# A change to a kernel

A Trainium2 kernel in raw Bass. Each change is traced through the code before it is run; then its result is given, and at the end why.

## The inputs

From the reference program:

~~~python
D_MODEL = 1024
BATCH = 1
SEQ = 512
DEPTH = 2
DEC_BATCH = 8
DEC_SEQ = 1
PAST_LEN = 4096
PAGE_SIZE = 128
N_EVEN = (DEPTH + 1) // 2
N_ODD = DEPTH // 2
GLA_HEADS = 4
GLA_DK = D_MODEL // 16
GLA_DV = D_MODEL // 8
GLA_K_WIDTH = GLA_HEADS * GLA_DK
GLA_V_WIDTH = GLA_HEADS * GLA_DV
GATE_RANK = 16
GATE_NORMALIZER = 16.0
POOL_WINDOWS = (2, 4, 8, 16)
POOL_GROUPS = len(POOL_WINDOWS)
POOL_WIDTH = D_MODEL // 2
POOL_GROUP_WIDTH = POOL_WIDTH // POOL_GROUPS
POOL_BUF = max(POOL_WINDOWS) - 1
EVEN_IN = 2 * GLA_K_WIDTH + 2 * GLA_V_WIDTH + GATE_RANK + POOL_WIDTH
RET_HEADS = 4
RET_DK = D_MODEL // RET_HEADS
RET_DV = 2 * RET_DK
RET_QK_WIDTH = RET_HEADS * RET_DK
RET_V_WIDTH = RET_HEADS * RET_DV
ODD_IN = 2 * RET_QK_WIDTH + 2 * RET_V_WIDTH
ROPE_BASE = 10000.0
D_FF = -(-8 * D_MODEL // (3 * 256)) * 256
CHUNK = 64
EPS = 1e-6
kernel_name = "hybrid_gla_pool_retnet_step"
_drawn_inputs = setup_inputs
def setup_inputs(seed: int = 0) -> dict:
    key = jax.random.key(seed)
    ks = jax.random.split(key, 24)
    f32 = jnp.float32
    def nrm(k, shape, scale):
        return jax.random.normal(k, shape, f32) * scale
    return {
        "x_prompt": nrm(ks[0], (BATCH, SEQ, D_MODEL), 1.0),
        "x_sample": nrm(ks[1], (DEC_BATCH, DEC_SEQ, D_MODEL), 1.0),
        "state_gla": nrm(ks[2], (N_EVEN, DEC_BATCH, GLA_HEADS, GLA_DK, GLA_DV), 0.5),
        "state_pool": nrm(ks[3], (N_EVEN, DEC_BATCH, POOL_BUF, POOL_WIDTH), 1.0),
        "state_ret": nrm(ks[4], (N_ODD, DEC_BATCH, RET_HEADS, RET_DK, RET_DV), 1.0),
        "norm_mix": 1.0 + nrm(ks[5], (DEPTH, D_MODEL), 0.02),
        "norm_ffn": 1.0 + nrm(ks[6], (DEPTH, D_MODEL), 0.02),
        "norm_final": 1.0 + nrm(ks[7], (D_MODEL,), 0.02),
        "w_in_even": nrm(ks[8], (N_EVEN, D_MODEL, EVEN_IN), D_MODEL ** -0.5),
        "w_gate_b": nrm(ks[9], (N_EVEN, GATE_RANK, GLA_K_WIDTH), GATE_RANK ** -0.5),
        "b_gate": nrm(ks[10], (N_EVEN, GLA_K_WIDTH), 0.1),
        "gla_gain": 1.0 + nrm(ks[11], (N_EVEN, GLA_DV), 0.02),
        "pool_w": nrm(ks[12], (N_EVEN, POOL_GROUPS, POOL_GROUP_WIDTH, POOL_GROUP_WIDTH),
                       POOL_GROUP_WIDTH ** -0.5),
        "pool_scale": 1.0 + nrm(ks[13], (N_EVEN, POOL_WIDTH), 0.02),
        "w_out_even": nrm(ks[14], (N_EVEN, GLA_V_WIDTH + POOL_WIDTH, D_MODEL),
                          (GLA_V_WIDTH + POOL_WIDTH) ** -0.5),
        "w_in_odd": nrm(ks[15], (N_ODD, D_MODEL, ODD_IN), D_MODEL ** -0.5),
        "w_out_odd": nrm(ks[16], (N_ODD, RET_V_WIDTH, D_MODEL), RET_V_WIDTH ** -0.5),
        "w_ffn_gate": nrm(ks[17], (DEPTH, D_MODEL, D_FF), D_MODEL ** -0.5),
        "w_ffn_up": nrm(ks[18], (DEPTH, D_MODEL, D_FF), D_MODEL ** -0.5),
        "w_ffn_down": nrm(ks[19], (DEPTH, D_FF, D_MODEL), D_FF ** -0.5),
    }
def setup_inputs(seed=0):
    import zlib
    import numpy as np
    out = dict(_drawn_inputs(seed))
    spreads = {}
    factors = {'norm_ffn': 2.875, 'norm_final': 2.864, 'gla_gain': 5.311, 'pool_scale': 3.709}
    for name, (base, spread) in spreads.items():
        noise = np.random.default_rng([zlib.crc32(name.encode()), seed]).standard_normal(out[name].shape)
        drawn = base * np.exp(spread * noise) if base else spread * noise
        out[name] = __import__('jax').numpy.asarray(drawn.astype(out[name].dtype))
    for name, factor in factors.items():
        out[name] = (out[name] * factor).astype(out[name].dtype)
    return out
~~~

## The kernel

This version passes the check below. Parts that the changes do not touch are left out, as marked.

~~~python
from contextlib import ExitStack
import numpy as np
import concourse.bass as bass
from concourse import mybir
F32 = mybir.dt.float32
F32R = mybir.dt.float32r
ACT = mybir.ActivationFunctionType
ALU = mybir.AluOpType
ds = bass.ds
P = 128
DM, KT = 1024, 8
NP_, NS, T = 512, 8, 520
HT = T // 2
BLK = NP_ // P
# ... lines 15 to 18 left out
HEADS = 4
# ... lines 20 to 36 left out
M_OI = M_D[0] + 8
# ... lines 38 to 43 left out
V_GAIN, V_GLA, V_PS, V_BG, V_KS, V_GM, V_N = 0, 40, 41, 45, 47, 63, 67
def build(nc, io):
# ... lines 46 to 53 left out
    whi = [fixed(f"whi{i}", [P, W_FULL], F32R) for i in range(2)]
    wlo = [fixed(f"wlo{i}", [P, W_FULL], F32R) for i in range(2)]
    x = fixed("x", [P, KT, T], F32)
    h = [fixed("h_hi", [P, KT, T], F32R), fixed("h_lo", [P, KT, T], F32R)]
# ... lines 58 to 63 stand in the diff
    vec = fixed("vec", [P, V_N], F32)
    eps = fixed("eps", [P, 8], F32)
    rt = fixed("rt", [P, 20], F32)
    rr = fixed("rr", [P, 20], F32)
# ... lines 68 to 103 left out
    o32, oh = region("o32", [P, 16, T], F32, 0)
# ... lines 105 to 109 left out
    PROB_OFF = o
# ... lines 111 to 117 left out
    sring, o = region("sring", [P, 4, 2, 512], F32, o)
    vs, o = region("vs", [64, 512], F32R, o)
    ks, o = region("ks", [P, 2, NS], F32, o)
    qs, o = region("qs", [P, 2, NS], F32, o)
    vsel, o = region("vsel", [P, NS], F32R, o)
    osel, o = region("osel", [P, P + NS], F32R, o)
    TAIL = 5632
    assert TAIL >= 1280 * 4 and TAIL + 2048 <= 4 * TB
    th, _ = region("th", [P, 512], F32R, PROB_OFF + TAIL)
    tl = at("tl", [P, 512], F32R, offset=RS_OFF)
    with ExitStack() as ctx:
        def sem(name):
            return ctx.enter_context(nc.semaphore(name))
        ps = [ctx.enter_context(nc.psum_tensor(f"ps{i}", [P, 2, 512], F32)) for i in range(2)]
        ax = [ctx.enter_context(nc.psum_tensor(f"ax{i}", [P, 512], F32)) for i in range(4)]
# ... lines 133 to 142 left out
        s_ms, s_rt, s_rr, s_bc, s_rstd = (sem("mean_square"), sem("rms"), sem("rms_inverted"),
# ... lines 144 to 164 left out
        r_pv, r_pvc, r_st, r_stc, r_sto = [sem(n) for n in (
# ... lines 166 to 171 left out
        r_vl, r_sel, r_ta, r_qs, r_th, r_tl, r_osr, r_ot, r_rc = [sem(n) for n in (
            "ret_dec_v_lo", "ret_selectors", "ret_dec_q0", "ret_dec_qsum", "ret_dec_sum_hi", "ret_dec_sum_lo",
            "ret_dec_o_rows", "ret_dec_o_turned", "ret_rstd_copied")]
        r_sq, r_acc, r_ms, r_rt, r_rr, r_bc = [sem(n) for n in (
            "ret_o_squared", "ret_squares", "ret_ms", "ret_rms", "ret_rms_inverted", "ret_rstd_spread")]
        r_sg, r_on, r_gd = sem("ret_silu"), sem("ret_normed"), sem("ret_gated")
# ... lines 178 to 183 left out
        def flat(t, i):
            return t[:, ds(i, 1), :].rearrange("p a n -> p (a n)")
# ... lines 186 to 196 left out
        def _(sp):
            def load(c, slot, src, idx, n):
# ... lines 199 to 201 left out
                sp.dma_start(raw[slot][:, 0:n],
                             src[ds(idx, 1)].rearrange("a p n -> p (a n)")).then_inc(s_raw[slot], 16)
# ... lines 204 to 213 left out
            for dst, name, s in ((ones, "ones", s_ones), (ident, "ident", s_id), (reset, "reset", s_reset),
                                 (wgb, "wgb", s_wgb), (gs, "gs", s_gsl), (poolw, "poolw", s_poolw),
                                 (pbuf, "pbuf", s_pbuf), (invc, "invc", s_invc)):
                sp.dma_start(dst[:], io[name]).then_inc(s, 16)
# ... lines 218 to 234 left out
            sp.wait_ge(r_sto, 16 * HEADS)
            for q in range(4):
                sp.wait_ge(r_so[q], 16 * HEADS * NS // 4)
        @block.scalar
        def _(act):
            def hi(c, slot, size, used):
# ... lines 241 to 243 left out
                act.activation(whi[slot][:, 0:size], raw[slot][:, 0:size], ACT.Copy).then_inc(s_whi, 1)
            def settled():
                act.sem_inc(s_astep, 1)
            def h_hi(n, m, ready):
                act.wait_ge(*ready)
                settled()
                act.activation(flat(h[0], m), flat(x, m), ACT.Copy, scale=gain(n, m)).then_inc(s_hhi, 1)
            def root(n):
# ... lines 252 to 254 left out
                act.activation(rstd[:, 0:NP_], ax[2][:], ACT.Copy)
                act.activation(rstd[:, NP_:T], ax[3][:, 72:72 + NS], ACT.Copy).then_inc(s_rstd, 1)
            act.wait_ge(s_wa, 16)
            act.activation(wa_hi[:], wa_raw[:], ACT.Copy).then_inc(s_wah, 1)
# ... lines 259 to 272 left out
            act.activation(et[:], et[:], ACT.Exp, scale=-1.0).then_inc(s_sp, 1)
# ... lines 274 to 277 left out
            act.activation(eb[:], et[:], ACT.Exp, scale=1.0 / 16).then_inc(s_eb, 1)
            act.activation(ex[:], et[:], ACT.Exp, scale=-1.0 / 16).then_inc(s_enb, 1)
            act.wait_ge(s_dl, 2)
            act.activation(ex[:, :, 0:NP_], ex[:, :, 0:NP_], ACT.Exp, scale=1.0 / 16).then_inc(s_edl, 1)
            e_hi(3)
            for b in range(BLK):
                act.wait_ge(s_vt, b + 1)
                act.activation(evtok[:, b, :], ax[b][:], ACT.Copy).then_inc(s_vtc, 1)
# ... lines 286 to 289 left out
            def pool_hi(q):
                act.wait_ge(s_mm, E_AT[f"p{q}"] + 1)
                act.activation(halves(op_hi, 4 + q), mt(E_AT[f"p{q}"]), ACT.Copy,
                               scale=vec[:, V_PS + q:V_PS + q + 1]).then_inc(s_ophi, 1)
            for q in range(4):
                act.wait_ge(s_at, q + 1)
                act.activation(att[:, q].rearrange("p b n -> p (b n)"), ax[q][:], ACT.Copy).then_inc(s_atc, 1)
            for q in range(2):
                act.wait_ge(s_kt, q + 1)
                act.activation(kdtok[:, 2 * q:2 * q + 2, :].rearrange("p b n -> p (b n)"), ax[q][:],
                               ACT.Copy).then_inc(s_ktc, 1)
# ... lines 301 to 303 left out
            act.activation(evs[:], ax[2][0:NS, :], ACT.Copy).then_inc(s_ktc, 1)
            pool_hi(1)
            e_hi(5)
            for name in E_ORDER[E_AT["g0"]:]:
# ... lines 308 to 311 left out
                if name == AFTER_O:
                    for k in range(HEADS):
                        act.wait_ge(s_o, k + 1)
                        act.activation(ev[:, k, 0:NP_], ax[k][:], ACT.Copy).then_inc(s_oc, 1)
                if name == AFTER_OD:
                    act.wait_ge(s_od, 1)
                    for r in range(2):
                        a = act.activation(ev[:, r:4:2, NP_:T], ax[r][:, 0:16].rearrange("p (i b) -> p i b", i=2), ACT.Copy)
# ... lines 320 to 322 left out
            act.activation(rt[:], ax[3][:, 64:84], ACT.Sqrt, bias=eps[:, 0:1], scale=8.0).then_inc(s_ort, 1)
            for q in range(HEADS):
                act.wait_ge(s_og, q + 1)
                act.activation(op_hi[:, q, :], tmp[q][:], ACT.Copy).then_inc(s_ophi, 1)
# ... lines 327 to 330 left out
            def ffn(l):
                c0, m0, d0, dm = C_F[l], M_F[l], C_D[l], M_D[l]
                nrm = 1 + 2 * l
                def pair(i, size, first=False):
                    for j in range(2):
                        n = 2 * i + j
                        g = FT * l + n
                        if first and j == 0:
# ... lines 339 to 341 left out
                        act.activation(t1[:], t0[:], ACT.Silu).then_inc(s_sg, 1)
# ... lines 343 to 345 left out
                        act.activation(flat(hid_hi, n), t3[:], ACT.Copy).then_inc(s_hidhi, 1)
                pair(0, W_FULL, first=True)
# ... lines 348 to 360 left out
            ffn(0)
            act.wait_ge(s_mm, M_OI)
            act.activation(vsel[:], ones[:, 8:16], ACT.Copy).then_inc(r_sel, 1)
            act.wait_ge(s_out, M_OI)
# ... lines 365 to 373 stand in the diff
                               ACT.Copy).then_inc(r_osc, 1)
            def finish_root(hp):
                act.wait_ge(r_ms, hp + 1)
                act.activation(rt[:, 0:5], ax[3][:, 64:69], ACT.Sqrt, bias=eps[:, 0:1], scale=2.0).then_inc(r_rt, 1)
            def finish_copy(hp):
                act.wait_ge(r_bc, hp + 1)
                act.activation(rs[:, 0:NP_], ax[2][:], ACT.Copy)
                act.activation(rs[:, NP_:T], ax[3][:, 72:72 + NS], ACT.Copy).then_inc(r_rc, 1)
            def decay(hh, b):
                n = 8 * hh + b
                act.wait_ge(r_in[b % 4], 16 * (2 * hh + b // 4 + 1))
                settled()
                act.activation(sring[:, b % 4].rearrange("p t n -> p (t n)"), sring[:, b % 4].rearrange("p t n -> p (t n)"),
# ... lines 387 to 397 stand in the diff
                def chunk(n):
                    hi(C_OI + 6 * hh + n + 2, n % 2, W_FULL, (s_mm, m0 + 2 * n + 2))
# ... lines 400 to 419 stand in the diff
                    act.wait_ge(r_z, 1)
                act.activation(vs[0:NS, :], ax[3][0:NS, :], ACT.Copy).then_inc(r_trc, 1)
                decay(hh, 0)
                decay(hh, 1)
                def silu(q):
                    act.wait_ge(s_out, m0 + 8 + q + 1)
                    if not first:
                        act.wait_ge(r_gd, 4 * hh)
                    act.activation(rg[:, q, :], tmp[q][:], ACT.Silu).then_inc(r_sg, 1)
# ... lines 429 to 439 stand in the diff
                    settled()
                    for b in range(2):
# ... lines 442 to 452 stand in the diff
                    settled()
                    act.activation(o32[:, ds(4 * hh + q, 1), 0:NP_].rearrange("p a n -> p (a n)"), ax[q % 2][:],
                                   ACT.Copy).then_inc(r_pvc, 1)
                def state(q):
# ... lines 457 to 495 stand in the diff
                out_hi(12 + q)
            with act.Fori(0, N_OO // 2) as i:
                for j in range(2):
# ... lines 499 to 504 left out
        def _(dve):
            def lo(c, slot, size):
                dve.wait_ge(s_whi, c + 1)
                dve.tensor_tensor(wlo[slot][:, 0:size], raw[slot][:, 0:size], whi[slot][:, 0:size].bitcast(F32),
                                  ALU.subtract).then_inc(s_wlo, 1)
            def h_lo(n, m):
                dve.wait_ge(s_hhi, 8 * n + m + 1)
                dve.scalar_tensor_tensor(out=flat(h[1], m), in0=flat(x, m), scalar=gain(n, m),
                                         in1=flat(h[0], m).bitcast(F32), op0=ALU.mult,
                                         op1=ALU.subtract).then_inc(s_hlo, 1)
# ... lines 515 to 517 left out
            def taken(m, par, out, other=None, op=ALU.mult):
# ... lines 519 to 521 left out
            dve.tensor_tensor(wa_lo[:], wa_raw[:], wa_hi[:].bitcast(F32), ALU.subtract).then_inc(s_wal, 1)
# ... lines 523 to 533 left out
            def z_tile(i):
                m = E_AT[f"z{i}"]
                dve.wait_ge(s_mm, m + 1)
                dve.tensor_scalar(halves(ex, i), mt(m), vec[:, V_BG + i:V_BG + i + 1], None, ALU.add).then_inc(s_out, 1)
# ... lines 538 to 541 left out
            for t in range(2):
                a = dve.tensor_tensor(a16[:, HT * t:HT * t + HT], ax[t][0:16, 0:HT], rstd[0:16, HT * t:HT * t + HT], ALU.mult)
# ... lines 544 to 554 left out
            dve.scalar_tensor_tensor(out=eb[:], in0=ex[:], scalar=0.0, in1=et[:], op0=ALU.min,
                                     op1=ALU.subtract).then_inc(s_la, 1)
            dve.wait_ge(s_la, 1)
            dve.wait_ge(s_reset, 16)
            for i in range(2):
                dve.tensor_tensor_scan(et[:, i, 0:NP_], reset[:], eb[:, i, 0:NP_], 0.0, ALU.mult, ALU.add).then_inc(s_b, 1)
# ... lines 561 to 564 left out
            dve.scalar_tensor_tensor(out=eq[:, :, 0:NP_], in0=eq[:, :, 0:NP_], scalar=0.125, in1=eb[:, :, 0:NP_],
                                     op0=ALU.mult, op1=ALU.mult).then_inc(s_qe, 1)
            dve.tensor_scalar(eq[:, :, NP_:T], eq[:, :, NP_:T], 0.125, None, ALU.mult).then_inc(s_qe, 1)
# ... lines 568 to 570 left out
            dve.tensor_tensor(ke[:, :, 0:NP_], ek[:, :, 0:NP_], ex[:, :, 0:NP_], ALU.mult).then_inc(s_ke, 1)
            dve.wait_ge(s_ke, 1)
            for i in range(2):
                dve.tensor_tensor(ex[:, i, 0:NP_].rearrange("p (c n) -> p c n", n=CH),
                                  et[:, i, CH - 1:NP_:CH].unsqueeze(2).to_broadcast([P, NCH, CH]),
                                  et[:, i, 0:NP_].rearrange("p (c n) -> p c n", n=CH), ALU.subtract).then_inc(s_dl, 1)
            e_take("v2", halves(ev, 2))
            dve.wait_ge(s_edl, 1)
            dve.tensor_tensor(ek[:, :, 0:NP_], ek[:, :, 0:NP_], ex[:, :, 0:NP_], ALU.mult).then_inc(s_kd, 1)
            dve.wait_ge(s_gsl, 16)
            dve.wait_ge(s_qe, 4)
            dve.tensor_tensor(gs[:].rearrange("p i b n -> p (i b) n"), gs[:].rearrange("p i b n -> p (i b) n"),
                              eas[:].rearrange("p i b -> p (i b)").unsqueeze(2).to_broadcast([P, 2 * NS, P]),
                              ALU.mult).then_inc(s_gsd, 1)
# ... lines 585 to 591 left out
            def pool_group(g):
                u, wdw = tmp[g % 2], 2 << g
                pooled = (rs, acc)[g % 2]
# ... lines 595 to 604 left out
                for lv in range(g + 1):
                    d, nxt = 1 << lv, (t2, t3)[lv % 2]
# ... lines 607 to 615 left out
                dve.scalar_tensor_tensor(out=pooled[:, NP_:T], in0=cur[:, 16:24], scalar=1.0 / wdw, in1=u[:, NP_:T],
                                         op0=ALU.mult, op1=ALU.subtract).then_inc(s_pm, 1)
# ... lines 618 to 636 left out
            for b in range(NS):
                dve.wait_ge(s_vb, b // 2 + 1)
                for i in range(2):
                    dve.scalar_tensor_tensor(out=gs[:, i, b, :],
                                             in0=ax[b // 2][:, 256 * (b % 2) + 128 * i:256 * (b % 2) + 128 * i + 128],
                                             scalar=ek[:, i, NP_ + b:NP_ + b + 1], in1=gs[:, i, b, :], op0=ALU.mult,
                                             op1=ALU.add).then_inc(s_dn, 1)
# ... lines 644 to 647 left out
            for c in range(NCH):
                for i in range(2):
# ... lines 650 to 652 left out
                    else:
                        dve.wait_ge(s_st, n - 1)
                        dve.scalar_tensor_tensor(out=states[:, i, c, :], in0=states[:, i, c - 1, :],
                                                 scalar=elast[:, i, c:c + 1], in1=u, op0=ALU.mult,
                                                 op1=ALU.add).then_inc(s_st, 1)
# ... lines 658 to 667 left out
            for q in range(HEADS):
                dve.wait_ge(s_obc, q + 1)
                dve.scalar_tensor_tensor(out=ev[:, q, 0:NP_], in0=ev[:, q, 0:NP_], scalar=vec[:, V_GLA:V_GLA + 1],
                                         in1=ax[q % 3][:], op0=ALU.mult, op1=ALU.mult)
                dve.scalar_tensor_tensor(out=ev[:, q, NP_:T], in0=ev[:, q, NP_:T], scalar=vec[:, V_GLA:V_GLA + 1],
                                         in1=ax[3][:, 96 + 8 * q:104 + 8 * q], op0=ALU.mult, op1=ALU.mult).then_inc(s_on, 1)
                dve.wait_ge(s_on, q + 1)
                dve.wait_ge(s_gs, q + 1)
                dve.tensor_tensor(tmp[q][:], ev[:, q, :], gsil[:, q, :], ALU.mult).then_inc(s_og, 1)
                dve.wait_ge(s_ophi, 5 + q)
                dve.tensor_tensor(op_lo[:, q, :], tmp[q][:], op_hi[:, q, :].bitcast(F32), ALU.subtract).then_inc(s_oplo, 1)
            def residual(m, par, row):
                taken(m, par, halves(x, row), halves(x, row), ALU.add)
# ... lines 681 to 686 left out
            def ffn(l):
                c0, m0, d0, dm = C_F[l], M_F[l], C_D[l], M_D[l]
                def pair(i, size, first=False):
                    for j in range(2):
                        n = 2 * i + j
                        g = FT * l + n
                        if first and j == 0:
# ... lines 694 to 697 left out
                            else:
                                for q in range(4):
                                    dve.wait_ge(r_so[q], 16 * HEADS * NS // 4)
                        want(dve, s_sg, g)
                        taken(m0 + 2 * n, m0 % 2, two(t0))
                        taken(m0 + 2 * n + 1, (m0 + 1) % 2, two(t2))
# ... lines 704 to 706 left out
                        dve.tensor_tensor(t3[:], t2[:], t1[:], ALU.mult).then_inc(s_hid, 1)
                        lo(c0 + n + 2, j, size)
                        dve.wait_ge(s_hidhi, g + 1)
                        dve.tensor_tensor(flat(hid_lo, n), t3[:], flat(hid_hi, n).bitcast(F32),
                                          ALU.subtract).then_inc(s_hidlo, 1)
                pair(0, W_FULL, first=True)
# ... lines 713 to 729 left out
            def finish_invert(hp):
                dve.wait_ge(r_rt, hp + 1)
                dve.reciprocal(rr[:, 0:5], rt[:, 0:5]).then_inc(r_rr, 1)
            def finish_gate(hp, q):
                o = flat(o32, 4 * hp + q)
                dve.wait_ge(r_rc, hp + 1)
                dve.wait_ge(r_sg, 4 * hp + q + 1)
                dve.tensor_tensor(o, o, rs[:], ALU.mult).then_inc(r_on, 1)
                dve.wait_ge(r_on, 4 * hp + q + 1)
                dve.tensor_tensor(o, o, flat(rg, q), ALU.mult).then_inc(r_gd, 1)
            def new_state(hh, b):
                dve.wait_ge(r_vb, 8 * hh + b + 1)
                dve.wait_ge(r_g, 8 * hh + b + 1)
                dve.wait_ge(r_ks, hh + 1)
                for t in range(2):
                    a = dve.scalar_tensor_tensor(out=sring[:, b % 4, t, :], in0=ax[2][:], scalar=ks[:, t, b:b + 1],
                                                 in1=sring[:, b % 4, t, :], op0=ALU.mult, op1=ALU.add)
# ... lines 747 to 758 stand in the diff
                def chunk(n):
                    lo(C_OI + 6 * hh + n + 2, n % 2, W_FULL)
                if first:
# ... lines 762 to 764 left out
                    for i in range(2):
                        dve.tensor_tensor(cs[:, i, :], cs[:, i, :], rstd[:], ALU.mult).then_inc(r_csr, 1)
                for t in range(4):
                    if t == 2 and not first:
# ... lines 769 to 781 stand in the diff
                    for u in range(2):
                        dve.wait_ge(s_mm, m0 + t + u + 1)
                        src = ps[(M_OI + t + u) % 2][:, :, 0:HT]
                        dve.tensor_tensor(two(tmp[u]), src, halves(cs, 0), ALU.mult)
                        dve.tensor_tensor(two(tmp[2 + u]), src, halves(cs, 1), ALU.mult).then_inc(s_out, 1)
                    dve.wait_ge(s_out, m0 + t + 2)
                    dve.tensor_tensor(dst[:, 0, :], t0[:], t3[:], ALU.subtract).then_inc(r_rot, 1)
                    dve.tensor_tensor(dst[:, 1, :], t1[:], t2[:], ALU.add).then_inc(r_rot, 1)
                rope(4, rq, 0)
# ... lines 791 to 797 stand in the diff
                dve.tensor_copy(qs[:], rq[:, :, NP_:T])
                dve.tensor_scalar(ks[:], rk[:, :, NP_:T], 1.0 / 16, None, ALU.mult).then_inc(r_ks, 1)
                dve.wait_ge(r_trc, 7 * hh + 5)
                dve.wait_ge(r_z, 1)
                dve.tensor_tensor(vs[32:32 + NS, :], ax[3][0:NS, :], vs[0:NS, :].bitcast(F32), ALU.subtract).then_inc(r_vl, 1)
                if not first:
# ... lines 804 to 807 left out
                def probs(j):
# ... lines 809 to 812 left out
                    dve.tensor_tensor(prob[:, at_:at_ + n], ax[j % 2][:, 0:n], dec[:, 0:n], ALU.mult).then_inc(r_p, 1)
                g_tile(0)
                probs(0)
# ... lines 816 to 851 stand in the diff
                out_lo(n)
            with dve.Fori(0, N_OO // 2) as i:
                for j in range(2):
# ... lines 855 to 861 left out
            for m in range(KT):
                dve.scalar_tensor_tensor(out=x[:, m, :], in0=x[:, m, :], scalar=gain(4, m), in1=rstd[:], op0=ALU.mult,
                                         op1=ALU.mult).then_inc(s_y, 1)
        @block.gpsimd
        def _(pool):
            pool.memset(eps[:], EPS).then_inc(s_eps, 1)
            def squares(n, m, ready):
                pool.wait_ge(*ready)
                if m == 0:
                    if n:
                        pool.wait_ge(s_ms, n)
                    pool.tensor_tensor(acc[:], x[:, m, :], x[:, m, :], ALU.mult).then_inc(s_acc, 1)
                else:
                    pool.wait_ge(s_acc, 8 * n + m)
                    pool.tensor_tensor(sq[:], x[:, m, :], x[:, m, :], ALU.mult).then_inc(s_sq, 1)
                    pool.wait_ge(s_sq, 7 * n + m)
                    pool.tensor_tensor(acc[:], acc[:], sq[:], ALU.add).then_inc(s_acc, 1)
            for m in range(KT):
                squares(0, m, (s_x[m // 2], 16))
            for q in range(HEADS):
# ... lines 882 to 893 left out
            for q in range(HEADS):
# ... lines 895 to 898 left out
                pool.tensor_tensor((sq, acc)[q % 2][:], ev[:, q, :], ev[:, q, :], ALU.mult).then_inc(s_osq, 1)
            pool.wait_ge(s_oms, 4)
            for n, m0 in ((1, M_EO), (2, M_D[0])):
                for m in range(KT):
                    squares(n, m, (s_out, m0 + m + 1))
# ... lines 904 to 924 stand in the diff
                    pool.dma_start(io["ret_s"][ds(4 * b + hh, 1)].rearrange("a p n -> p (a n)"),
                                   sring[:, b % 4, :, :].rearrange("p t n -> p (t n)")).then_inc(r_so[b % 4], 16)
                    if b + 3 < NS or not last:
                        if b or not first:
                            pool.wait_ge(r_so[(b + 3) % 4], 16 * (2 * hh + (b + 3) // 4))
                            pool.wait_ge(r_qs, 8 * hh + b)
                            pool.sem_inc(s_pstep, 1)
                        dec_load(hh + (b + 3) // NS, (b + 3) % NS)
                    if b == 1 and not last:
# ... lines 934 to 939 stand in the diff
                               rst[:].rearrange("p t n -> p (t n)")).then_inc(r_sto, 16)
            pool.wait_ge(s_mm, M_OI)
            pool.memset(vs[:].bitcast(F32), 0.0).then_inc(r_z, 1)
            pool.dma_start(dec[:], io["dec"][0]).then_inc(r_d, 16)
            for b in range(3):
                dec_load(0, b)
            pool.wait_ge(s_ms, 3)
            head(0)
# ... lines 948 to 954 stand in the diff
                    squares(n, m, (s_out, m0 + m + 1))
        @block.tensor
        def _(pe):
            def product(m, par, ks_, lhs, rhs, first, last, before=None, after=None, count=True, banks=None):
                dst = banks or [ps[par][:, t, 0:HT] for t in range(2)]
                if first and not (isinstance(m, int) and m == 2):
                    want(pe, s_out, m - 1)
                for n, (kw, kx) in enumerate(ks_):
                    if before:
                        before(kx)
                    for q, (a, b) in enumerate(((0, 0), (0, 1), (1, 0))):
                        for t in range(2):
                            ins = pe.matmul(dst[t], lhs(a, kw), rhs[b][:, kx, HT * t:HT * t + HT],
                                            start=(first and n == 0 and q == 0), stop=(last and n == len(ks_) - 1 and q == 2))
                    if after:
                        after(n)
                if count:
                    ins.then_inc(s_mm if last else s_half, 1)
# ... lines 973 to 977 left out
            def mean_square(src, col, sem_):
                for i, (a, _, _) in enumerate(BLOCKS):
                    ins = pe.matmul(ax[3][:, col + i:col + i + 1], src[:, a:a + P], ones[:, 0:1], start=True, stop=True)
                ins.then_inc(sem_, 1)
            def spread_blocks(bank, col, rcol, blocks):
                for i in blocks:
                    a, c, n = BLOCKS[i]
                    dst = ax[bank][:, a:a + P] if i < BLK else ax[3][:, col:col + NS]
                    ins = pe.matmul(dst, rr[:, rcol + i:rcol + i + 1].to_broadcast([P, P]), ident[:, c:c + n],
# ... lines 987 to 990 left out
            def norm_sum(n):
# ... lines 992 to 995 left out
                mean_square(acc, 64, s_ms)
# ... lines 997 to 1004 left out
            def e_tile(name):
# ... lines 1006 to 1018 left out
                elif name[0] == "p":
# ... lines 1020 to 1024 left out
                    src = (rs, acc)[g % 2]
                    for t in range(2):
                        ins = pe.matmul(ps[m % 2][:, t, 0:HT], poolw[:, g, :], src[:, HT * t:HT * t + HT],
# ... lines 1028 to 1035 left out
            def gla_turn_v():
                for b in range(BLK):
# ... lines 1038 to 1040 left out
                    for q in range(4):
                        ins = pe.transpose(ax[b][:, P * q:P * q + P], ev[:, q, P * b:P * b + P], ident[:])
                    ins.then_inc(s_vt, 1)
            def gla_att():
                pe.wait_ge(s_qe, 2)
                pe.wait_ge(s_ke, 1)
                for q in range(HEADS):
# ... lines 1048 to 1053 left out
            def gla_turn_k():
                pe.wait_ge(s_kd, 1)
                for q in range(2):
                    pe.wait_ge(s_atc, q + 1)
                    for b in range(2):
                        for i in range(2):
                            ins = pe.transpose(ax[q][:, 256 * b + P * i:256 * b + P * i + P],
                                               ek[:, i, P * (2 * q + b):P * (2 * q + b) + P], ident[:])
# ... lines 1062 to 1089 left out
            def gla_out():
                pe.wait_ge(s_st, 2 * NCH)
                for q in range(HEADS):
# ... lines 1093 to 1128 left out
            for q in range(HEADS):
                pe.wait_ge(s_oc, 4)
                pe.wait_ge(s_osq, q + 1)
                mean_square((sq, acc)[q % 2], 64 + 5 * q, s_oms)
            pe.wait_ge(s_orr, 1)
            pe.wait_ge(s_odc, 1)
            for q in range(HEADS):
                spread_blocks(3, 96 + 8 * q, 5 * q, [BLK])
            for q in range(HEADS):
# ... lines 1138 to 1154 left out
            def ffn(l):
                c0, m0, d0, dm = C_F[l], M_F[l], C_D[l], M_D[l]
                def pair(i, first=False):
                    for j in range(2):
                        n = 2 * i + j
                        pe.wait_ge(s_wlo, c0 + n + 1)
                        for u in range(2):
                            start = first and j == 0 and u == 0
# ... lines 1163 to 1165 left out
                pair(0, first=True)
# ... lines 1167 to 1179 left out
            def dec_out(hh, b):
                if b == 0:
                    pe.wait_ge(r_vl, hh + 1)
                    if isinstance(hh, int) and hh == 0:
                        pe.wait_ge(r_sel, 3)
                pe.wait_ge(r_tl, 8 * hh + b + 1)
                for part in (th, tl):
                    ins = pe.matmul(ax[3][:], osel[:, NS - 1 - b:NS - 1 - b + P], part[:], start=(b == 0 and part is th),
                                    stop=(b == NS - 1 and part is tl))
                ins.then_inc(r_os, 1)
            def turn_out(hp):
# ... lines 1191 to 1201 stand in the diff
            def head(hh):
                m0 = M_OI + 12 * hh
                first = isinstance(hh, int) and hh == 0
                def tile_(t):
                    if t % 2 == 0:
                        pe.wait_ge(s_wlo, C_OI + 6 * hh + t // 2 + 1)
                    start = first and t == 0
                    product(m0 + t, (M_OI + t) % 2, KS, weights((t // 2) % 2, P * (t % 2), 256), h, True, True,
                            before=h_ready(2) if start else None, after=norm_inside(2) if start else None)
                def turn_v(b):
                    if b < 2:
                        if not first:
# ... lines 1214 to 1217 left out
                    for q in range(4):
                        ins = pe.transpose(ax[b % 2][:, P * q:P * q + P], rv[:, q, P * b:P * b + P], ident[:])
                    ins.then_inc(r_tr, 1)
                def turn_vs():
                    if not first:
                        pe.wait_ge(r_rc, hh)
                    for q in range(4):
                        ins = pe.transpose(ax[3][0:NS, P * q:P * q + P], rv[:, q, NP_:T], ident[:])
# ... lines 1226 to 1233 left out
                def turn_k(q):
                    pe.wait_ge(r_p, 4 * hh + 3 + q)
                    for b in range(2):
                        for i in range(2):
                            ins = pe.transpose(ax[q][:, 256 * b + P * i:256 * b + P * i + P],
                                               rk[:, i, P * (2 * q + b):P * (2 * q + b) + P], ident[:])
                    ins.then_inc(r_tr, 1)
                def pv(q):
                    pe.wait_ge(*((r_trc, 7 * hh + 6 + q) if q < 2 else (r_pvc, 4 * hh + q - 1)))
# ... lines 1243 to 1249 left out
                def state(q):
                    pe.wait_ge(r_pvc, 4 * hh + 3 + q)
# ... lines 1252 to 1254 left out
                def spread_v(b):
                    want(pe, r_sn, 8 * hh + b)
                    if b == 0:
                        pe.wait_ge(r_vl, hh + 1)
                        if first:
                            pe.wait_ge(r_sel, 3)
                            pe.wait_ge(s_rstd, 3)
# ... lines 1262 to 1286 stand in the diff
                scores(0)
                scores(1)
                spread_v(0)
# ... lines 1290 to 1318 stand in the diff
            last = HEADS - 1
            def out_part(n, a, b, after=None):
                if a == 0:
                    pe.wait_ge(s_wlo, C_OO + n + 1)
# ... lines 1323 to 1334 stand in the diff
                for j in range(2):
                    n = 2 * i + j
                    pe.wait_ge(s_wlo, C_OO + n + 1)
                    product(M_OO + n, (M_OO + j) % 2, [(k, k) for k in OO_ORDER], weights(j, 0, P), (o_hi, o_lo), True,
# ... lines 1339 to 1350 left out
def tables():
# ... lines 1352 to 1356 left out
    gamma = 1.0 - 2.0 ** (-5.0 - np.arange(HEADS))
# ... lines 1358 to 1364 left out
    return dict(cs=cs, dec=dec, kscale=kscale.astype(f), gm=gm.astype(f), reset=reset,
                invc=np.tile(inv[None], (P, 1, 1)).astype(f), ident=np.eye(P, dtype=f),
# ... lines 1367 to 1369 left out
def kernel(**inputs):
# ... lines 1371 to 1377 left out
    for hh in range(HEADS):
# ... lines 1379 to 1382 left out
    arrays = dict(
# ... lines 1384 to 1396 left out
        ret_in=v["state_ret"][0].reshape(NS * HEADS, P, 1024),
        cs=c["cs"], dec=c["dec"], reset=c["reset"], invc=c["invc"], ident=c["ident"], ones=c["ones"])
    outs = dict(y=(P, KT, T), gla_p=(P, 2, P), gla_s=(P, 2, NS, P), rows=(P, 4, NS + 1, 15),
                ret_p=(HEADS, P, 1024), ret_s=(NS * HEADS, P, 1024))
# ... lines 1401 to 1408 left out
    return (y[None, :NP_], y[NP_:, None],
            r["out_gla_p"].transpose(1, 0, 2).reshape(1, 1, HEADS, 64, P),
            r["out_gla_s"].transpose(2, 1, 0, 3).reshape(1, NS, HEADS, 64, P),
            rows[None, NS:], rows[None, :NS],
            r["out_ret_p"].reshape(1, 1, HEADS, 256, 512),
            r["out_ret_s"].reshape(1, NS, HEADS, 256, 512))
~~~

## The check

Each version is built for the chip and then run in the instruction-level simulator with its race detector on. The run must end, and the outputs must be finite and agree with the reference within bounds. A version can fail by a data race, a semaphore race, a deadlock, NaN or inf, wrong values, a read of memory that it has not written, or a refusal by the build. The simulator fills memory that was never written with NaN and refuses most reads of bytes that still belong to an earlier tile.

## Change 1, to the kernel above

~~~diff
--- before.py
+++ after.py
@@ -58,6 +58,7 @@
     rstd, acc, sq, rs, t0, t1, t2, t3 = [fixed(n, [P, T], F32)
                                          for n in ("rstd", "acc", "sq", "rs", "t0", "t1", "t2", "t3")]
     tmp = [t0, t1, t2, t3]
+    qbuf = [sq, acc]
     RS_OFF = cursor[0] - 5 * ((TB + 31) // 32 * 32)
     ident = fixed("ident", [P, P], F32)
     ones = fixed("ones", [P, 16], F32)
@@ -365,9 +366,11 @@
             act.activation(osel[:], rstd[:, 0:P + NS], ACT.Copy, scale=0.0).then_inc(r_sel, 1)
             act.wait_ge(r_sel, 2)
             act.activation(osel[:, NS - 1:NS], ones[:, 1:2], ACT.Copy).then_inc(r_sel, 1)
-            def finish_o(hp):
+            def finish_rows(hp):
+                act.wait_ge(r_sg, 4 * hp + 4)
                 act.wait_ge(r_os, 8 * hp + 8)
-                act.activation(acc[0:NS, 0:512], ax[3][0:NS, :], ACT.Copy).then_inc(r_osr, 1)
+                act.activation(t2[0:NS, 0:512], ax[3][0:NS, :], ACT.Copy).then_inc(r_osr, 1)
+            def finish_turned(hp):
                 act.wait_ge(r_ot, hp + 1)
                 settled()
                 act.activation(o32[:, ds(4 * hp, 4), NP_:T], ax[3][:, 0:32].rearrange("p (d b) -> p d b", d=4),
@@ -387,11 +390,11 @@
                                ACT.Copy, scale=vec[:, ds(V_GM + hh, 1)]).then_inc(r_g, 1)
             def q_first(hh, b):
                 act.wait_ge(r_sn, 8 * hh + b + 1)
-                act.activation(sq[:, 0:512], sring[:, b % 4, 0, :], ACT.Copy, scale=qs[:, 0, b:b + 1]).then_inc(r_ta, 1)
+                act.activation(qbuf[b % 2][:, 0:512], sring[:, b % 4, 0, :], ACT.Copy, scale=qs[:, 0, b:b + 1]).then_inc(r_ta, 1)
             def sum_hi(hh, b):
                 want(act, r_os, 8 * hh + b)
                 act.wait_ge(r_qs, 8 * hh + b + 1)
-                act.activation(th[:], sq[:, 0:512], ACT.Copy).then_inc(r_th, 1)
+                act.activation(th[:], qbuf[b % 2][:, 0:512], ACT.Copy).then_inc(r_th, 1)
             def head(hh):
                 m0 = M_OI + 12 * hh
                 first = isinstance(hh, int) and hh == 0
@@ -400,20 +403,21 @@
                 if first:
                     root(2)
                 else:
-                    q_first(hh - 1, 7)
                     sum_hi(hh - 1, 7)
+                    finish_rows(hh - 1)
                 chunk(0)
                 if not first:
-                    finish_o(hh - 1)
+                    finish_turned(hh - 1)
                 chunk(1)
+                if not first:
+                    finish_root(hh - 1)
                 for b in range(BLK):
                     act.wait_ge(r_tr, 7 * hh + b + 1)
                     act.activation(vtok[:, b, :], ax[b % 2][:], ACT.Copy).then_inc(r_trc, 1)
                     if b == 1:
                         chunk(2)
-                if not first:
-                    finish_root(hh - 1)
-                    finish_copy(hh - 1)
+                    if b == 0 and not first:
+                        finish_copy(hh - 1)
                 chunk(3)
                 act.wait_ge(r_tr, 7 * hh + 5)
                 if first:
@@ -429,11 +433,12 @@
                 silu(0)
                 decay(hh, 2)
                 q_first(hh, 0)
+                sum_hi(hh, 0)
                 silu(1)
                 chunk(4)
-                sum_hi(hh, 0)
                 decay(hh, 3)
                 q_first(hh, 1)
+                sum_hi(hh, 1)
                 silu(2)
                 for q in range(2):
                     act.wait_ge(r_tr, 7 * hh + 6 + q)
@@ -442,11 +447,11 @@
                         a = act.activation(ktok[:, 2 * q + b, :], ax[q][:, 256 * b:256 * b + 256], ACT.Copy,
                                            scale=vec[:, ds(V_KS + 4 * hh + 2 * q + b, 1)])
                     a.then_inc(r_trc, 1)
-                sum_hi(hh, 1)
                 q_first(hh, 2)
+                sum_hi(hh, 2)
                 silu(3)
                 chunk(5)
-                sum_hi(hh, 2)
+                decay(hh, 4)
                 q_first(hh, 3)
                 def pv(q):
                     act.wait_ge(r_pv, 4 * hh + q + 1)
@@ -457,39 +462,41 @@
                     act.wait_ge(r_st, 2 * hh + q + 1)
                     act.activation(rst[:, q, :], ax[q][:], ACT.Copy).then_inc(r_stc, 1)
                 pv(0)
-                decay(hh, 4)
+                sum_hi(hh, 3)
                 pv(1)
-                sum_hi(hh, 3)
                 q_first(hh, 4)
+                decay(hh, 5)
                 pv(2)
-                decay(hh, 5)
+                sum_hi(hh, 4)
                 pv(3)
-                sum_hi(hh, 4)
                 q_first(hh, 5)
                 decay(hh, 6)
+                sum_hi(hh, 5)
                 state(0)
-                sum_hi(hh, 5)
                 q_first(hh, 6)
                 decay(hh, 7)
+                sum_hi(hh, 6)
                 state(1)
-                sum_hi(hh, 6)
+                q_first(hh, 7)
             head(0)
             with act.Fori(1, HEADS) as hh:
                 head(hh)
-            q_first(HEADS - 1, 7)
             sum_hi(HEADS - 1, 7)
             def out_hi(n):
                 k = OO_ORDER[n]
                 act.activation(o_hi[:, k, :], o32[:, k, :], ACT.Copy).then_inc(s_ohi, 1)
-            for n in range(8):
+            for n in range(4):
                 out_hi(n)
+            finish_rows(HEADS - 1)
+            for n in range(4, 8):
+                out_hi(n)
+            finish_turned(HEADS - 1)
             act.wait_ge(r_sto, 16 * HEADS)
             out_hi(8)
             out_hi(9)
-            finish_o(HEADS - 1)
+            finish_root(HEADS - 1)
             out_hi(10)
             out_hi(11)
-            finish_root(HEADS - 1)
             finish_copy(HEADS - 1)
             for q in range(4):
                 act.wait_ge(r_gd, 4 * (HEADS - 1) + q + 1 if q < 2 else 16)
@@ -747,12 +754,13 @@
                 a.then_inc(r_sn, 1)
             def q_sum(hh, b):
                 dve.wait_ge(r_ta, 8 * hh + b + 1)
-                dve.scalar_tensor_tensor(out=sq[:, 0:512], in0=sring[:, b % 4, 1, :], scalar=qs[:, 1, b:b + 1],
-                                         in1=sq[:, 0:512], op0=ALU.mult, op1=ALU.add).then_inc(r_qs, 1)
+                buf = qbuf[b % 2][:, 0:512]
+                dve.scalar_tensor_tensor(out=buf, in0=sring[:, b % 4, 1, :], scalar=qs[:, 1, b:b + 1], in1=buf,
+                                         op0=ALU.mult, op1=ALU.add).then_inc(r_qs, 1)
             def sum_lo(hh, b):
                 want(dve, r_os, 8 * hh + b)
                 dve.wait_ge(r_th, 8 * hh + b + 1)
-                dve.tensor_tensor(tl[:], sq[:, 0:512], th[:].bitcast(F32), ALU.subtract).then_inc(r_tl, 1)
+                dve.tensor_tensor(tl[:], qbuf[b % 2][:, 0:512], th[:].bitcast(F32), ALU.subtract).then_inc(r_tl, 1)
             def head(hh):
                 m0 = M_OI + 12 * hh
                 first = isinstance(hh, int) and hh == 0
@@ -769,13 +777,14 @@
                         dve.wait_ge(r_os, 8 * hh)
                     taken(m0 + t, (M_OI + t) % 2, halves(rv, t))
                     if t == 0 and not first:
-                        q_sum(hh - 1, 7)
                         sum_lo(hh - 1, 7)
                     if t == 1:
                         chunk(0)
                     if t == 3:
                         chunk(1)
                 dve.wait_ge(r_csr, 2)
+                if not first:
+                    finish_invert(hh - 1)
                 def rope(t, dst, k):
                     want(dve, r_rot, 4 * hh + 2 * k)
                     want(dve, r_sg, 4 * hh)
@@ -791,7 +800,6 @@
                 chunk(2)
                 if not first:
                     dve.wait_ge(r_sto, 16 * hh)
-                    finish_invert(hh - 1)
                 rope(6, rk, 1)
                 chunk(3)
                 dve.wait_ge(r_rot, 4 * hh + 4)
@@ -816,36 +824,38 @@
                 probs(1)
                 new_state(hh, 0)
                 q_sum(hh, 0)
+                sum_lo(hh, 0)
                 g_tile(1)
                 chunk(4)
                 probs(2)
                 probs(3)
-                sum_lo(hh, 0)
                 new_state(hh, 1)
                 q_sum(hh, 1)
+                sum_lo(hh, 1)
                 g_tile(2)
-                sum_lo(hh, 1)
                 new_state(hh, 2)
                 q_sum(hh, 2)
+                sum_lo(hh, 2)
                 g_tile(3)
                 chunk(5)
-                for b in range(2, 7):
+                new_state(hh, 3)
+                q_sum(hh, 3)
+                for b in range(3, 7):
+                    new_state(hh, b + 1)
                     sum_lo(hh, b)
-                    new_state(hh, b + 1)
-                    if b < 6:
-                        q_sum(hh, b + 1)
+                    q_sum(hh, b + 1)
             head(0)
             with dve.Fori(1, HEADS) as hh:
                 head(hh)
-            q_sum(HEADS - 1, 7)
             sum_lo(HEADS - 1, 7)
             def out_lo(n):
                 k = OO_ORDER[n]
                 dve.wait_ge(s_ohi, n + 1)
                 dve.tensor_tensor(o_lo[:, k, :], o32[:, k, :], o_hi[:, k, :].bitcast(F32), ALU.subtract).then_inc(s_olo, 1)
             for n in range(12):
+                if n == 10:
+                    finish_invert(HEADS - 1)
                 out_lo(n)
-            finish_invert(HEADS - 1)
             for q in range(4):
                 finish_gate(HEADS - 1, q)
             for n in range(12, 16):
@@ -904,21 +914,31 @@
             def dec_load(hh, b):
                 pool.dma_start(sring[:, b % 4, :, :].rearrange("p t n -> p (t n)"),
                                io["ret_in"][ds(4 * b + hh, 1)].rearrange("a p n -> p (a n)")).then_inc(r_in[b % 4], 16)
-            def finish_squares(hp):
+            def squares_prompt(hh, q):
+                src = o32[:, ds(4 * hh + q, 1), 0:NP_].rearrange("p a n -> p (a n)")
+                if q == 0:
+                    pool.wait_ge(r_sg, 4 * hh + 4)
+                else:
+                    pool.wait_ge(r_acc, 5 * hh + q)
+                pool.wait_ge(r_pvc, 4 * hh + q + 1)
+                dst = (t1 if q else t0)[:, 0:NP_]
+                pool.tensor_tensor(dst, src, src, ALU.mult).then_inc(r_sq if q else r_acc, 1)
+                if q:
+                    pool.wait_ge(r_sq, 5 * hh + q)
+                    pool.tensor_tensor(t0[:, 0:NP_], t0[:, 0:NP_], t1[:, 0:NP_], ALU.add).then_inc(r_acc, 1)
+            def squares_decode(hp):
+                pool.wait_ge(r_acc, 5 * hp + 4)
                 pool.wait_ge(r_osc, hp + 1)
-                for q in range(4):
-                    dst = acc if q == 0 else sq
-                    src = flat(o32, 4 * hp + q)
-                    if q:
-                        pool.wait_ge(r_acc, 4 * hp + q)
-                    pool.tensor_tensor(dst[:], src, src, ALU.mult).then_inc(r_sq if q else r_acc, 1)
-                    if q:
-                        pool.wait_ge(r_sq, 3 * hp + q)
-                        pool.tensor_tensor(acc[:], acc[:], sq[:], ALU.add).then_inc(r_acc, 1)
+                src = o32[:, ds(4 * hp, 4), NP_:T]
+                pool.tensor_tensor(t1[:, 0:4 * NS].rearrange("p (d b) -> p d b", d=4), src, src, ALU.mult).then_inc(r_sq, 1)
+                pool.wait_ge(r_sq, 5 * hp + 4)
+                pool.tensor_tensor(t1[:, 4 * NS:6 * NS], t1[:, 0:2 * NS], t1[:, 2 * NS:4 * NS], ALU.add).then_inc(r_sq, 1)
+                pool.wait_ge(r_sq, 5 * hp + 5)
+                pool.tensor_tensor(t0[:, NP_:T], t1[:, 4 * NS:5 * NS], t1[:, 5 * NS:6 * NS], ALU.add).then_inc(r_acc, 1)
             def head(hh, last=False):
                 first = isinstance(hh, int) and hh == 0
                 if not first:
-                    finish_squares(hh - 1)
+                    squares_decode(hh - 1)
                 for b in range(NS):
                     pool.wait_ge(r_sn, 8 * hh + b + 1)
                     pool.sem_inc(s_pstep, 1)
@@ -934,6 +954,8 @@
                         pool.wait_ge(r_p, 4 * hh + 4)
                         pool.sem_inc(s_pstep, 1)
                         pool.dma_start(dec[:], io["dec"][ds(hh + 1, 1)].rearrange("a p n -> p (a n)")).then_inc(r_d, 16)
+                    for q in {4: (0, 1), 5: (2,), 6: (3,)}.get(b, ()):
+                        squares_prompt(hh, q)
                 pool.wait_ge(r_stc, 2 * hh + 2)
                 pool.sem_inc(s_pstep, 1)
                 pool.dma_start(io["ret_p"][ds(hh, 1)].rearrange("a p n -> p (a n)"),
@@ -948,7 +970,7 @@
             with pool.Fori(1, HEADS - 1) as hh:
                 head(hh)
             head(HEADS - 1, last=True)
-            finish_squares(HEADS - 1)
+            squares_decode(HEADS - 1)
             pool.wait_ge(r_ms, 4)
             for n, m0 in ((3, M_OO), (4, M_D[1])):
                 for m in range(KT):
@@ -1191,11 +1213,11 @@
                 pe.wait_ge(r_osr, hp + 1)
                 pe.sem_inc(s_tstep, 1)
                 for d in range(4):
-                    ins = pe.transpose(ax[3][:, NS * d:NS * d + NS], acc[0:NS, P * d:P * d + P], ident[0:NS, 0:NS])
+                    ins = pe.transpose(ax[3][:, NS * d:NS * d + NS], t2[0:NS, P * d:P * d + P], ident[0:NS, 0:NS])
                 ins.then_inc(r_ot, 1)
             def finish_sum(hp):
-                pe.wait_ge(r_acc, 4 * hp + 4)
-                mean_square(acc, 64, r_ms)
+                pe.wait_ge(r_acc, 5 * hp + 5)
+                mean_square(t0, 64, r_ms)
             def finish_spread(hp):
                 pe.wait_ge(r_rr, hp + 1)
                 spread(2, 72, 0, r_bc)
@@ -1262,25 +1284,23 @@
                     pe.matmul(ax[2][:], vsel[0:64, b:b + 1].to_broadcast([64, P]), vs[:], start=True, stop=True).then_inc(r_vb, 1)
                 tile_(0)
                 if not first:
-                    dec_out(hh - 1, 6)
+                    dec_out(hh - 1, 7)
                 tile_(1)
                 if not first:
-                    dec_out(hh - 1, 7)
+                    turn_out(hh - 1)
                 tile_(2)
+                tile_(3)
                 if not first:
-                    turn_out(hh - 1)
-                tile_(3)
+                    finish_sum(hh - 1)
                 tile_(4)
+                if not first:
+                    finish_spread(hh - 1)
                 turn_v(0)
                 turn_v(1)
                 tile_(5)
                 turn_v(2)
                 turn_v(3)
-                if not first:
-                    finish_sum(hh - 1)
                 tile_(6)
-                if not first:
-                    finish_spread(hh - 1)
                 tile_(7)
                 turn_vs()
                 tile_(8)
@@ -1290,29 +1310,30 @@
                 tile_(9)
                 scores(2)
                 scores(3)
+                dec_out(hh, 0)
                 spread_v(1)
                 tile_(10)
                 turn_k(0)
                 turn_k(1)
-                dec_out(hh, 0)
+                dec_out(hh, 1)
                 spread_v(2)
                 tile_(11)
-                dec_out(hh, 1)
+                dec_out(hh, 2)
                 spread_v(3)
                 pv(0)
                 pv(1)
-                dec_out(hh, 2)
                 spread_v(4)
+                dec_out(hh, 3)
                 pv(2)
                 pv(3)
-                dec_out(hh, 3)
                 spread_v(5)
+                dec_out(hh, 4)
                 state(0)
-                dec_out(hh, 4)
                 spread_v(6)
+                dec_out(hh, 5)
                 state(1)
-                dec_out(hh, 5)
                 spread_v(7)
+                dec_out(hh, 6)
             head(0)
             with pe.Fori(1, HEADS) as hh:
                 head(hh)
@@ -1323,12 +1344,9 @@
                 product(M_OO + n, (M_OO + n) % 2, [(k, k) for k in OO_ORDER[a:b]], weights(n % 2, 0, P), (o_hi, o_lo),
                         a == 0, b == 16, before=(lambda k: pe.wait_ge(s_olo, OO_ORDER.index(k) + 1)) if n == 0 else None,
                         after=after, count=b == 16)
-            dec_out(last, 6)
-            out_part(0, 0, 12, lambda n: {3: lambda: dec_out(last, 7),
-                                          9: lambda: turn_out(last)}.get(n, lambda: None)())
-            out_part(1, 0, 12)
-            finish_sum(last)
-            finish_spread(last)
+            out_part(0, 0, 12, lambda n: {1: lambda: dec_out(last, 7), 5: lambda: turn_out(last),
+                                          10: lambda: finish_sum(last)}.get(n, lambda: None)())
+            out_part(1, 0, 12, lambda n: finish_spread(last) if n == 1 else None)
             out_part(0, 12, 16)
             out_part(1, 12, 16)
             with pe.Fori(1, N_OO // 2) as i:
~~~

### Trace

1. Hunks in order.
 - `qbuf = [sq, acc]`: an alias list with no allocation, so `RS_OFF` is unmoved.
 - ACT `finish_o` splits into `finish_rows` (`ax[3]` to `t2`, `r_sg`/`r_os`/`r_osr`) and `finish_turned` (`ax[3]` to `o32`, `r_ot`/`r_osc`).
 - ACT `q_first`, `sum_hi` use `qbuf[b % 2]`.
 - ACT `head`: `q_first(7)` moves to the head's end. The finish steps, `sum_hi` and `decay(4)`, `decay(5)` move.
 - ACT tail: `finish_rows`, `finish_turned`, `finish_root` go between the `out_hi` calls.
 - DVE `q_sum`, `sum_lo` use `qbuf`; `finish_invert` and `sum_lo` move. In the tail, `finish_invert` goes before `out_lo(10)`.
 - Pool: squares move to `t0`, `t1`, split into prompt and decode parts; `r_sq` and `r_acc` count 5 per head.
 - PE: `turn_out` reads `t2`, `finish_sum` reads `t0`, `dec_out(b)` comes earlier. In the tail, the callbacks are at 1, 5 and 10 of `out_part(0, 0, 12)`, and `finish_spread` is inside `out_part(1, 0, 12)`.

2. `qbuf` reuse. Is `sq` for b=2 overwritten while b=0 is in use? ACT runs `sum_hi(hh, 0)` before `q_first(hh, 2)`. `q_first(hh, 2)` waits `r_sn` >= 8hh+3, from `new_state(2)`. On DVE that follows `sum_lo(hh, 1)`, which waits `r_th` 8hh+2. The last DVE read of `sq` for b=0 is `sum_lo(hh, 0)`; PE `spread_v(2)` comes after `dec_out(hh, 1)`, whose `r_tl` 8hh+2 counts completions of a FIFO engine, and `new_state(2)` needs it. For the late loop, `q_first(hh, 5)` writes `acc` after `r_sn` 8hh+6, from `new_state(5)`. PE `spread_v(5)` follows `dec_out(hh, 3)`, which waits `r_tl` 8hh+4, so `sum_lo(3)` has finished with `acc`. Closed.

3. Squares counts. For head 0: q=0 gives `r_acc` 1. Then q=1,2,3 give `r_sq` 1,2,3 and `r_acc` 2,3,4. Decode gives `r_sq` 4,5 and `r_acc` 5. The waits `5 * hp + 4`, `5 * hp + 5` and `pe.wait_ge(r_acc, 5 * hp + 5)` fit; head 1 starts at 5 and 5. `t1[:, 32:48]` and `t0[:, 512:520]` are in bounds. All operands are SBUF, which Pool may access.

4. Are `t0`, `t1`, `t2` still in use? Their last readers in a head are the `silu` activations; `r_sg` 4hh+4 gates both `squares_prompt` and `finish_rows`. The next writer is `rope(4)` on DVE, waiting `s_mm` m0+5. PE places `turn_out` and `finish_sum` before `tile_(4)`, and the Trainium skill states that matmuls start and complete in program order. The reads are finished by then.

5. `th` and `tl`. `tl` sits at `RS_OFF`, the start of `rs` (fifth from the end of the 8 buffers). `finish_copy(hh-1)` writes `rs` after `r_bc`, which PE raises after `dec_out(hh-1, 7)` read `tl`. `finish_copy` is now between `vtok` copies 0 and 1; PE `finish_spread` precedes `turn_v(0)`, so `r_bc` does not wait on it. `th` is in the region after `PROB_OFF`, whose other holders are left out. The wait on `r_os` 8hh at t == 2 still precedes the later `rv` writes, and `sum_hi(hh, 0)` follows the wait on `r_tr` 7hh+5. Nothing printed contradicts this.

6. Can a middle head (hh=1) hang at its start? ACT `sum_hi(0, 7)` needs `r_qs` 8, now supplied at the end of head 0. PE: `tile_(0)`, then `dec_out(0, 7)` after DVE `sum_lo(0, 7)`. ACT `finish_rows(0)` then passes `r_os` 8, and PE `turn_out` passes `r_osr` 1 after `tile_(1)`. `finish_turned` and `chunk(1)` (needs `tile_(3)`) follow. `finish_sum(0)` needs `r_acc` 5 from Pool, which needs `r_osc` 1. `finish_root`, `finish_invert` and `finish_spread` follow with no return to a later tile.

7. The late loop of a head: `decay(4)` needs the load made at Pool b=1 (`r_sn` 2, `r_qs` 1). `decay(7)` needs the load at Pool b=4, issued before that pass's `squares_prompt`. DVE `new_state(4)` needs `spread_v(4)`, which comes after `pv(0)`, `pv(1)` and not after `dec_out(3)`. The same holds for b=5 to 7. No cycle there.

8. The tail, in engine order. ACT: `sum_hi(3, 7)`, `out_hi(0)` to `out_hi(3)`, `finish_rows(3)`, `out_hi(4)` to `out_hi(7)`, `finish_turned(3)`, the `r_sto` wait, `out_hi(8)`, `out_hi(9)`, `finish_root(3)`, `out_hi(10)`. PE runs `out_part(0, 0, 12)`, where `before` is `pe.wait_ge(s_olo, OO_ORDER.index(k) + 1)` because n == 0. In `product`, `before(kx)` precedes the matmuls of index n and `after(n)` follows them.
 - After index 1: `dec_out(3, 7)` needs `s_olo` 2, hence `out_hi(1)`. Supplied.
 - After index 5: `turn_out` needs `s_olo` 6, hence `out_hi(5)`, which follows `finish_rows`. `r_os` 32 came at index 1, so ACT gets there. Supplied.
 - After index 10: `finish_sum(last)` needs index 10's matmuls issued, so `s_olo` >= 11.

9. Who supplies `s_olo` 11? DVE `out_lo(10)`, which waits `s_ohi` 11, given by ACT `out_hi(10)`. But ACT stands earlier, in `finish_root(HEADS - 1)`: `act.wait_ge(r_ms, hp + 1)`, that is `r_ms` >= 4. The only printed increment of `r_ms` is `mean_square(t0, 64, r_ms)` in `finish_sum`. Heads 1 to 3 call it for hp = 0, 1, 2, so `r_ms` is 3. The fourth comes from the callback after index 10.

10. Could `s_olo` or `s_ohi` start ahead? Their printed uses are `out_hi`, `out_lo` and these waits. `out_lo(n)` waiting for n + 1 fits a count from zero; the gated linear attention part uses `s_ophi` and `s_oplo`. Ten `out_hi` calls give `s_ohi` 10 and at most `s_olo` 10, so PE stops before index 10.

11. DVE closes the same loop by a second path: at n == 10 it calls `finish_invert(HEADS - 1)`, waiting `r_rt` 4 from ACT's `finish_root`, before `out_lo(10)`. In the old code the last callback inside this product was at index 9, needing only `out_hi(9)`, which ACT issued before its wait. The old `finish_sum` came after both parts, with `out_hi(10)` and `out_hi(11)` ahead of `finish_root`. The new callback is one index later than ACT's order permits.

12. Weighing. Steps 2 to 7 give no earlier fault on the printed lines. The cycle is certain on every schedule: PE waits `s_olo` 11, DVE waits `r_rt` 4, ACT waits `r_ms` 4, and PE must pass index 10 to give `r_ms` 4. Pool also stays at `r_ms` 4. The forecast is a hang in the last output projection.

Verdict before the run: it deadlocks (chance of passing: 3 in 100).

### Result

The version deadlocked.

~~~text
DeadlockException: Deadlock detected!
simulate(): machine quiescent with 52 timeline(s) still parked — deadlock:
  core 0 I-1189: parked on SemWait { wait: SyncWait { sync_type: semaphore, id: 218, ant_name: Some("ret_ms"), wait_mode: sem_ge_imm, wait_value: Some(4), wait_reg: None }, receive_overhead_ns: 8 }
  core 0 I-2431: parked on SemWait { wait: SyncWait { sync_type: semaphore, id: 219, ant_name: Some("ret_rms"), wait_mode: sem_ge_imm, wait_value: Some(4), wait_reg: None }, receive_overhead_ns: 7 }
[cut]
~~~

## Trying a fix

Steps 9 to 11 found this cycle. `ret_ms` at 4 is the wait of ACT's `finish_root` or of Pool, and `ret_rms` at 4 is DVE's `finish_invert`. PE, in the cut part, needs `s_olo` 11 for index 10, before the `finish_sum` that would give `ret_ms` 4.

~~~diff
--- before.py
+++ after.py
@@ -1346,5 +1346,5 @@
                         after=after, count=b == 16)
             out_part(0, 0, 12, lambda n: {1: lambda: dec_out(last, 7), 5: lambda: turn_out(last),
-                                          10: lambda: finish_sum(last)}.get(n, lambda: None)())
+                                          9: lambda: finish_sum(last)}.get(n, lambda: None)())
             out_part(1, 0, 12, lambda n: finish_spread(last) if n == 1 else None)
             out_part(0, 12, 16)
~~~

After index 9 PE needs only `s_olo` 10, from `out_hi(9)` and `out_lo(9)`, both ahead of the root and the inversion. `r_acc` 20 follows `turn_out` at index 5 through `finish_turned` and Pool. `finish_spread` then finds `r_rr` 4 supplied. No count or buffer changes. The remaining risk is a race in the moved squares or `t0` to `t2` that the hang hid, or a conflict in left-out lines; steps 2 to 7 make that less likely. Chance of passing: 85 in 100.

The patched version passed the check.

The run confirms that with `finish_sum(last)` at index 9 the cycle is gone and no second fault was behind it in the simulator; the patched version was not run on a chip. The printed part of the message does not show PE's own wait; that one is read from the code, and the patch, which changes only the index, bears it out. The patch cures the fault. PE now waits for the sum one index earlier in its queue. By the counts, index 10 could stay if `out_hi(10)` preceded `finish_root(HEADS - 1)` and `out_lo(10)` preceded `finish_invert(HEADS - 1)`; that was not run.

## Why change 1 failed

A wait placed in an engine's queue holds back everything behind it, so a callback inside `product`, together with every wait ahead of it in that queue, may need only what the other engines issue before they wait on its result. The rule comes from the code's per-engine order and semaphore counts. Before the change, `finish_sum` stood behind both parts and so needed `s_olo` 12. That was safe because ACT issued `out_hi(10)` and `out_hi(11)` before `finish_root`, and DVE issued all twelve `out_lo` calls before `finish_invert`. With the new order on ACT and DVE, the old place of `finish_sum` would hang too. The same program on a chip would hang as well, since the sequencers wait on the same semaphores (not run).

The trace in hindsight. Steps 8 and 9 decided it, and step 11 found the second path, through `finish_invert`. Step 10 took `s_ohi` and `s_olo` to start at zero partly from the printed uses; the parked waits agree with that. Step 5 left `th`'s neighbours open on left-out lines; the patched version keeps those lines and passes, which settles it for the simulator.

To carry over. When a step is moved into a callback inside a product that waits per index, compare the index's required count with how many producer steps each engine issues before it waits on that callback's result, on every engine in the loop.
